# A change to a kernel

A Trainium2 kernel in raw Bass. Each change is traced through the code before it is run; then its result is given, and at the end why.

## The inputs

From the reference program:

~~~python
D_MODEL = 1024
BATCH = 1
SEQ = 256
DEPTH = 1
D_MIX = D_MODEL
D_CONV = D_MIX // 2
D_RET = D_MIX - D_CONV
N_RET_HEADS = 4
RET_HEAD_DIM = D_RET // N_RET_HEADS
CONV_WIDTH = 31
CHUNK = 128
D_FF = ((8 * D_MODEL // 3 + 255) // 256) * 256
D_PLE = 256
ROPE_BASE = 10000.0
EPS = 1e-6
D_IN = 2 * D_CONV + 4 * D_RET
DEPTH_2 = 2
GRID_W = 64
CTX_LEN = 256
N_MIXERS = 2
HEAD_DIM = 64
DA_HEADS = D_MODEL // (2 * HEAD_DIM)
NA_HEADS = D_MODEL // HEAD_DIM
NA_WIN_ROWS = 8
NA_WIN_COLS = 16
D_FF_2 = ((8 * D_MODEL + 3 * 256 - 1) // (3 * 256)) * 256
ROPE_THETA = 10000.0
Q_BLOCK = 128
_drawn_inputs = setup_inputs
def setup_inputs(seed=0):
    out = dict(first_inputs(seed))
    for name, value in second_inputs(seed + 1).items():
        if name != "x":
            out[name + "_2"] = value
    return out
def setup_inputs(seed=0):
    import zlib
    import numpy as np
    out = dict(_drawn_inputs(seed))
    spreads = {}
    factors = {'mix_pre_norm': 4.377,
     'conv_dw_b': 4.599,
     'conv_ln_w': 8.0,
     'conv_ln_b': 8.0,
     'mix_post_norm': 7.416,
     'ffn_pre_norm': 7.502,
     'ffn_post_norm': 8.0,
     'ple_post_norm': 8.0,
     'ada_b_2': 4.408,
     'norm_mix_2': 8.0,
     'norm_ffn_2': 5.067,
     'da_lambda_q1_2': 7.526,
     'da_lambda_k1_2': 8.0,
     'da_subln_2': 8.0,
     'na_rpb_2': 200.0,
     'norm_final_2': 23.274}
    for name, (base, spread) in spreads.items():
        noise = np.random.default_rng([zlib.crc32(name.encode()), seed]).standard_normal(out[name].shape)
        drawn = base * np.exp(spread * noise) if base else spread * noise
        out[name] = __import__('jax').numpy.asarray(drawn.astype(out[name].dtype))
    for name, factor in factors.items():
        out[name] = (out[name] * factor).astype(out[name].dtype)
    return out
~~~

## The kernel

This version passes the check below. Parts that the changes do not touch are left out, as marked.

~~~python
from contextlib import ExitStack
import numpy as np
import concourse.bass as bass
from concourse import mybir
F32 = mybir.dt.float32
F32R = mybir.dt.float32r
BF16 = mybir.dt.bfloat16
ALU = mybir.AluOpType
ACT = mybir.ActivationFunctionType
AX_X = mybir.AxisListType.X
P = 128
D = 1024
KT = D // P
SEQ = 256
NT = 2 * SEQ
# ... lines 16 to 19 left out
SLOTS = 4
# ... lines 21 to 27 left out
PHASES = [("in_u", 4), ("in_f", 6), ("in_v", 2), ("out", 4), ("pp", 1), ("gu", 22), ("dn", 12), ("pg", 4)]
for _l in range(2):
    PHASES += [(f"q{_l}", 4), (f"k{_l}", 4), (f"v{_l}", 4), (f"wo{_l}", 4), (f"gu{_l}", 22), (f"dn{_l}", 12)]
class Phase:
    def __init__(self, name, step0, steps, pair0):
        self.name, self.step0, self.steps, self.pair0 = name, step0, steps, pair0
        self.per_pair = 3 if name.startswith("dn") else 1
        self.body = 1 if name == "pp" else 2 * self.per_pair
        self.iters = steps // self.body
        self.pairs = 0 if name == "pp" else steps // self.per_pair
def plan():
    out, step, pair = {}, 0, 0
    for name, steps in PHASES:
        out[name] = ph = Phase(name, step, steps, pair)
        step += steps
        pair += ph.pairs
    return out, step
PH, STEPS = plan()
UNITS = 2 * STEPS
PP0 = 2 * PH["pp"].step0
PP_ROW = 2 * PH["pg"].step0 - 2
PP_BANKS = (0, 1, 0, 7)
Q0, QP0 = 2 * PH["q0"].step0, PH["q0"].pair0
CHUNKS, CHUNK = 4, 6
WOVEN = CHUNK * (CHUNKS - 1)
ATT0 = 3 * DA_H
def chunk_unit(n):
    j, m, half = n // CHUNK, n % CHUNK // 2, n % 2
    return Q0 + 8 * m + 2 * j + half
# ... lines 57 to 60 left out
SUMMED = {"post1": "out", "fpost1": "dn", "ple1": "pg", "f0": "wo0", "m1": "dn0", "f1": "wo1", "final": "dn1"}
# ... lines 62 to 75 left out
for _n, _per, _slots in (("gu", 1, 2), ("dn", 3, 3), ("gu0", 2, 2), ("dn0", 3, 2)):
    ADA_WOVEN[_n] = (_per, _slots, _at, _per * PH[_n].pairs)
    _at += _per * PH[_n].pairs
ADA_EARLY = ADA_WOVEN["gu0"][2]
# ... lines 80 to 97 left out
def build(nc, wall, wada, cond, xin, pin, par, tab, tab_ret, tab_rope, tab_mask, rpb, out):
    with ExitStack() as ctx:
# ... lines 100 to 126 left out
        h = sb("h", [P, KT, NT])
        xs_at = cursor[0]
        xh = sb("xh", [P, KT, NT], F32R)
        xl = sb("xl", [P, KT, NT], F32R)
        y = sb("y", [P, KT, NT])
        y_at = cursor[0] - 4 * KT * NT
        raw = sb("raw", [P, SLOTS, HALF, 256])
        wh = sb("wh", [P, SLOTS, HALF, 256], F32R)
        wl = sb("wl", [P, SLOTS, HALF, 256], F32R)
        rstd = sb("rstd", [P, SEQ])
        rcol = sb("rcol", [P, NT // P])
# ... lines 138 to 145 left out
        BIG = 4 * FT * NT * 2
# ... lines 147 to 149 left out
        sq = at("sq", [P, KT, NT], xs_at)
        fh = {SEQ: at("fh1", [P, FT, SEQ], big_at, F32R), NT: at("fh2", [P, FT, NT], big_at, F32R)}
        fl = {SEQ: at("fl1", [P, FT, SEQ], big_at + 4 * FT * SEQ, F32R),
              NT: at("fl2", [P, FT, NT], big_at + 4 * FT * NT, F32R)}
        sil = at("sil", [P, 2, NT], y_at)
        ft = at("ft", [P, 2, NT], y_at + 8 * NT)
# ... lines 156 to 179 left out
        qk = r.take("qk", [P, 2, KT, NT])
        vv = r.take("vv", [P, 4, D])
        rope = r.take("rope", [P, 2, SEQ])
        qkr = r.take("qkr", [P, 2, 2, NT])
# ... lines 184 to 192 left out
        q1 = r.take("q1", [P, KT, SEQ])
        k1 = r.take("k1", [P, KT, NT])
        v1 = r.take("v1", [P, 4, D])
# ... lines 196 to 198 left out
        qks = r.take("qks", [P, 2, SEQ + NT])
# ... lines 200 to 203 left out
        landed = [S(f"landed{k}") for k in range(SLOTS)]
# ... lines 205 to 221 left out
        def ada_slot(name, s):
            return ada_late[:, s, :] if name in ("gu0", "dn0") else ada[:, s, :]
        rstd_ps, sums_ps, acc_ps = ps[:, 4, :], ps[:, 7, 0:NT // P], ps[:, 7, SEQ:NT]
        conv_ps = ps[:, 6:8, :].rearrange("p a (b c) -> p (a b) c", b=2)
        def par_ap(name, a=0, n=None):
            o, w = PAT[name]
            n = w - a if n is None else n
            return prm[:, o + a:o + a + n]
        def run(eng, ph, body, peel=0):
            if ph.iters - peel > 1:
                with eng.Fori(0, ph.iters - peel) as i:
                    body(i)
            elif ph.iters - peel == 1:
                body(0)
            for i in range(ph.iters - peel, ph.iters):
                body(i)
        def pair_done(eng, ph, i, pair):
            eng.wait_ge(units_done, i * (2 * ph.body) + (2 * ph.step0 + 2 * ph.per_pair * (pair + 1) + SLOTS))
        def steps(eng, iters, per, depth, step):
            for w in range(per):
                step(0, w)
            with eng.Fori(1, iters) as i:
                for w in range(per):
                    step(i, w)
            for w in range(depth):
                step(iters, w)
        def live(i, w, iters, per):
            return not isinstance(i, int) or 0 <= i * per + w < iters * per
        def square_sums(name, n):
            if n == SEQ:
                return y[:, 5:7, SEQ:NT], y[:, 7, SEQ:NT]
# ... lines 253 to 256 left out
        class Link:
# ... lines 258 to 263 left out
            def steps(self, iters, per, depth, links, step):
                def counted(i, w):
                    if not isinstance(i, int):
# ... lines 267 to 270 left out
                    if not isinstance(i, int) and w == per - 1:
                        assert self.n == links, (self.n, links)
                        self.n, self.off = self.n0 + links * (iters - 1), 0
                steps(self.eng, iters, per, depth, counted)
        block = ctx.enter_context(nc.Block())
        @block.sync
        def _(sp):
            def load(u_, slot, at_=None):
                sp.wait_ge(lo_ready, u_ + 1)
                sp.dma_start(raw[:, slot, :, :], wall[u_ if at_ is None else at_, :, :, :]).then_inc(landed[slot], 16)
            def swap_halves(j):
                sp.wait_ge(bank_free, QP0 + 3 * j + 2 + 2)
                for b in range(4):
                    src, dst = slice(32 * b, 32 * b + 32), slice(32 * (b ^ 1), 32 * (b ^ 1) + 32)
                    for m in range(2):
                        sp.dma_start(sww[dst, m, 2 * j:2 * j + 2, :], qk[src, m, 2 * j:2 * j + 2, 0:SEQ]).then_inc(S("swap_in"), 16)
            def load_ada(name, i, s, moved=0):
                per, slots, a0, _ = ADA_WOVEN[name]
                n = 2 * per
                if s < slots and last_tenant(name, s) is not None:
                    sp.wait_ge(ada_used, last_tenant(name, s) + 1 + ADA_SLOTS)
                sp.wait_ge(ada_used, i * n + (a0 + s + 1 + ADA_SLOTS - slots))
                if name == "gu0" and s == 0:
                    sp.wait_ge(S("xl_ready"), XL_COUNT["f0"])
                row = ada_row(i * n + a0 + s) if isinstance(i, int) else i * n + (a0 + s + moved)
                sp.dma_start(ada_slot(name, s % slots), wada[row, :, :]).then_inc(ada_landed[s % slots], 16)
            def load_bias(t, rr, kr):
                src = bass.AP(rpb.tensor, (kr + 7 - 2 * t - rr) * 31 + 15 - 63, [[1, 64], [15 * 31, NA_H], [1, 64]])
                sp.dma_start(bias[64 * rr:64 * rr + 64, t, :, 64 * kr:64 * kr + 64], src).then_inc(S("bias_in"), 16)
            def stream(u0, u1, name=None):
                if name is None and u0 <= PP0 < u1:
                    stream(u0, PP0)
                    for half in range(2):
                        load(PP0 + half, (PP0 + half) % SLOTS, PP_ROW + half)
                    stream(PP0 + 2, u1)
                    return
                back = 2 if PP0 < u0 < 2 * PH["pg"].step0 else 0
                n = SLOTS if name is None else 4 * PH[name].per_pair
                a = 0 if name is None else 2 * ADA_WOVEN[name][0]
# ... lines 310 to 316 stand in the diff
                        for s_ in turn:
                            load_ada(name, i, s_, moved)
                ends = [0, (u1 - u0) // n]
                if name == "gu":
                    ends.insert(1, (2 * KT - ADA_WOVEN[name][2]) // a)
                if name == "dn":
# ... lines 323 to 328 stand in the diff
                                body(i, KT if name == "gu" and i0 else 0)
                for u_ in range(u0 + (u1 - u0) // n * n, u1):
                    load(u_, u_ % SLOTS, u_ - back)
            sp.dma_start(h[:, :, 0:SEQ], xin[:, :, 0:SEQ]).then_inc(S("x_in"), 16)
            sp.dma_start(csb[:], bass.AP(cond.tensor, 0, [[0, P], [D, 2], [1, D]])).then_inc(S("cond_in"), 16)
            for s in range(2):
                load(s, s)
            sp.dma_start(prm[:], par).then_inc(S("prm_in"), 16)
            sp.dma_start(ident[:], tab).then_inc(S("tab_in"), 16)
            sp.dma_start(dt_[:], tab_ret[:, 0:RET_H * 384].rearrange("p (a b) -> p a b", a=RET_H))\
                .then_inc(S("ret_in"), 16)
            sp.dma_start(rcs[:], tab_ret[:, RET_H * 384:].rearrange("p (a b) -> p a b", a=2))\
                .then_inc(S("ret_in"), 16)
            for u_ in range(2, 2 * PH["in_u"].steps):
                load(u_, u_ % SLOTS)
                if u_ >= 2:
                    load_ada("in_u", 0, u_ - 2)
            sp.dma_start(h[:, :, SEQ:NT], xin[:, :, SEQ:NT]).then_inc(S("ctx_in"), 16)
            at_ = 2 * PH["in_u"].steps
            for name in list(ADA_WOVEN)[1:]:
                if name == "gu0":
                    stream(at_, Q0)
                    for n in range(CHUNKS * CHUNK):
                        if n % CHUNK == 4 and n >= 10:
                            swap_halves((n - 10) // CHUNK)
                        load(Q0 + n, (Q0 + n) % SLOTS, chunk_unit(n))
                    at_ = Q0 + CHUNKS * CHUNK
                    for u_ in range(at_, at_ + 8):
                        if u_ == at_ + 4:
                            swap_halves(CHUNKS - 1)
                        load(u_, u_ % SLOTS)
                    at_ += 8
                if at_ < 2 * PH[name].step0:
                    stream(at_, 2 * PH[name].step0)
                at_ = 2 * (PH[name].step0 + PH[name].steps)
                stream(2 * PH[name].step0, at_, name)
            bias_unit = 2 * PH["q1"].step0 + SLOTS
            stream(at_, bias_unit)
            for n in range(16):
                load(bias_unit + n, (bias_unit + n) % SLOTS)
# ... lines 369 to 378 left out
        def _(pool):
            def low(u_, slot):
                pool.wait_ge(hi_ready, u_ + 1)
                nc.gpsimd.tensor_tensor(wl[:, slot, :, :], raw[:, slot, :, :], wh[:, slot, :, :].bitcast(F32),
                                        ALU.subtract).then_inc(lo_ready, 1)
            pool.sem_inc(lo_ready, SLOTS)
            nc.gpsimd.memset(eps[:], EPS).then_inc(S("consts"), 1)
            nc.gpsimd.memset(ones[:], 1.0).then_inc(S("consts"), 1)
            def lows(u0, u1):
                with pool.Fori(0, (u1 - u0) // SLOTS) as i:
                    for s in range(SLOTS):
                        low(i * SLOTS + (u0 + s), (u0 + s) % SLOTS)
                for u_ in range(u0 + (u1 - u0) // SLOTS * SLOTS, u1):
                    low(u_, u_ % SLOTS)
            ends = [Q0 + CHUNK, 2 * PH["wo1"].step0]
            first = 2 * PH["out"].step0
            lows(0, first)
# ... lines 396 to 410 left out
            gate0, ple0 = 2 * PH["gu"].step0, 2 * PH["pg"].step0
            lows(first, gate0 + 2)
# ... lines 413 to 415 left out
            lows(ple0 + 2, ends[0])
            def rotate(head):
# ... lines 418 to 428 left out
                nc.gpsimd.tensor_copy(qkr[:, hh, :, SEQ:NT], qk[:, :, hd, SEQ:NT]).then_inc(S("qkr_ready"), 1)
            pool.wait_ge(S("rope_in"), 16)
            for j in range(CHUNKS):
                for head in (2 * j, 2 * j + 1):
                    u_ = Q0 + CHUNK * (j + 1) + head % 2
                    low(u_, u_ % SLOTS)
                    rotate(head)
                if j < CHUNKS - 1:
                    for u_ in range(Q0 + CHUNK * (j + 1) + 2, Q0 + CHUNK * (j + 2)):
                        low(u_, u_ % SLOTS)
            lows(Q0 + CHUNK * CHUNKS + 2, ends[1])
            pool.wait_ge(bank_free, PH["v1"].pair0 + 2)
            with pool.Fori(0, KT // 2) as i:
                for b in range(2):
                    pool.wait_ge(S("ns_ready"), i * 4 + (2 * b + 2))
                    kt = bass.ds(i * 2 + b, 1)
                    nc.gpsimd.tensor_copy(qks[:, b, 0:SEQ], q1[:, kt, :].rearrange("p a b -> p (a b)"))
                    nc.gpsimd.tensor_copy(qks[:, b, SEQ:], k1[:, kt, :].rearrange("p a b -> p (a b)")).then_inc(S("qks_ready"), 1)
            lows(ends[1], UNITS)
        @block.scalar
        def _(act):
            def high(u_, n, slot):
                act.wait_ge(landed[slot], n * 16)
                act.wait_ge(units_done, u_ + 1)
                nc.scalar.activation(wh[:, slot, :, :], raw[:, slot, :, :], ACT.Copy).then_inc(hi_ready, 1)
            def high_step(ph, i, j):
                for half in range(2):
                    c = 2 * (ph.step0 + j + 1) + half
# ... lines 457 to 462 stand in the diff
                        high_step(ph, i, j)
                run(act, ph, body, peel)
            preloads = [0]
            def preload(func):
                if preloads[0]:
                    act.wait_ge(S("preloaded"), preloads[0])
                nc.scalar.activation(idle[:], eps[:], func).then_inc(S("preloaded"), 1)
                preloads[0] += 1
            def root(name, n, t0=0):
                act.wait_ge(S("sum_ready"), NORMS.index(name) + 1)
                nc.scalar.activation(rcol[:, t0 // P:n // P], sums(name)[:, t0 // P:n // P], ACT.Sqrt, scale=1.0 / D,
                                     bias=eps[:, 0:1]).then_inc(S("root_ready"), 1)
            def square_pair(ph, name, n, p, src=None):
                m = list(SUMMED).index(name)
                new = square_sums(name, n)[0]
                if p:
                    act.wait_ge(S("acc_ready"), 3 * m + p)
                if src is None:
                    pair_done(act, ph, 0, p)
                    src = pair_banks(p % 2, n)
                elif n == NT and p == 3:
                    for o in range(2):
                        if o == 0:
                            act.wait_ge(S("tile_ready"), 1 + (name == "m1"))
                        else:
                            act.wait_ge(bank_free, ph.pair0 + p + 3)
                        nc.scalar.activation(new[:, o, :], src[:, 2 * p + o, 0:n], ACT.Square).then_inc(S("sq_new"), 1)
                    return
# ... lines 491 to 493 left out
                nc.scalar.activation(new, src, ACT.Square).then_inc(S("sq_new"), 2)
            def stream_summed(ph, name, n, src=None):
                preload(ACT.Sqrt)
                for j in range(ph.steps):
                    high_step(ph, 0, j)
                    if name == "post1" and j == 0:
                        act.wait_ge(S("p_in"), 16)
                        nc.scalar.activation(pth[:], ptf[:], ACT.Copy).then_inc(S("p_hi"), 1)
                    if j and j % ph.per_pair == 0:
                        square_pair(ph, name, n, j // ph.per_pair - 1, src)
                ahead = [PP0 + 2 + half for half in range(2)] if name == "post1" else []
                for u_ in ahead[:1]:
                    high(u_, u_ // SLOTS + 1, u_ % SLOTS)
                square_pair(ph, name, n, 3, src)
                root(name, n)
                for u_ in ahead[1:]:
                    high(u_, u_ // SLOTS + 1, u_ % SLOTS)
            def norm(name, src, n, h_count=None, t0=0):
                preload(ACT.Sqrt)
                for k in range(KT):
                    if h_count is not None:
                        act.wait_ge(S("h_ready"), h_count + k + 1)
                    nc.scalar.activation(sq[:, k, t0:n], src[:, k, t0:n], ACT.Square).then_inc(S("sq_ready"), 1)
                root(name, n, t0)
            def split(sem, count0, src, n, scale=None, between=None):
                for k in range(KT):
                    if between and k in between:
                        between[k](k // 2)
# ... lines 522 to 529 stand in the diff
                        nc.scalar.activation(xh[:, k, t], y[:, k, t], ACT.Identity,
                                             bias=mod[:, l, section(l, shift) + k, c:c + 1]).then_inc(S("xh_ready"), 1)
            act.sem_inc(S("ne_ready"), 4)
            act.wait_ge(S("x_in"), 16)
            for k in range(KT):
                nc.scalar.activation(sq[:, k, 0:SEQ], h[:, k, 0:SEQ], ACT.Square).then_inc(S("sq_ready"), 1)
            act.wait_ge(S("cond_in"), 16)
            nc.scalar.activation(csb[:], csb[:], ACT.Silu).then_inc(S("cond_ready"), 1)
            act.wait_ge(S("consts"), 2)
            preload(ACT.Sqrt)
            root("pre1", SEQ)
            for u_ in range(2):
                high(u_, 1, u_)
            split("xr_ready", 0, y, SEQ, par_ap("mix_pre"))
            def condition_to(banks):
                for c in range(2):
                    nc.scalar.activation(banks[c], csb[:, c, :].rearrange("p (a b) -> p a b", a=2), ACT.Copy)\
                        .then_inc(S("cond_psum"), 1)
            act.wait_ge(S("cond_ready"), 1)
            condition_to(csb_ps)
            def take(ph, i, j, dst, src, func):
                pair_done(act, ph, i, j)
                act.wait_ge(bank_free, i * 2 + (ph.pair0 + j + 2))
                settled(act)
                nc.scalar.activation(dst, src, func).then_inc(bank_free, 1)
            for j in range(2):
                high_step(PH["in_u"], 0, j)
                if j == 0:
                    preload(ACT.Sigmoid)
                take(PH["in_u"], 0, j, u[:, 2 * j:2 * j + 2, :], pair_banks(j, SEQ), ACT.Sigmoid)
            for j in range(2):
                high_step(PH["in_u"], 1, j)
            def take_qkg(i):
                gate = isinstance(i, int)
                if gate:
                    act.wait_ge(bank_free, PH["in_f"].pair0 + 4 + 2)
                    for half in range(2):
                        a, b = slice(64 * half, 64 * half + 64), slice(64 - 64 * half, 128 - 64 * half)
                        act.dma_start(sw[a, :, :], u[b, 4:12, :]).then_inc(S("ret_swap"), 16)
                for j in range(2):
                    high_step(PH["in_f"], i, j)
                    take(PH["in_f"], i, j, u[:, bass.ds(i * 4 + (2 * j + 4), 2), :], pair_banks(j, SEQ),
                         ACT.Silu if gate else ACT.Copy)
                    if gate:
                        act.wait_ge(S("ctx_in"), 16)
                        for k in range(4 * j, 4 * j + 4):
                            nc.scalar.activation(sq[:, k, SEQ:NT], h[:, k, SEQ:NT], ACT.Square).then_inc(S("sq_ready"), 1)
            run(act, PH["in_f"], take_qkg, peel=1)
            for j in range(2):
                high_step(PH["in_v"], 0, j)
# ... lines 580 to 584 left out
            root("c0", NT, SEQ)
# ... lines 586 to 589 left out
                .then_inc(S("ret_sq"), 1)
            act.wait_ge(S("ret_ssq"), 1)
            nc.scalar.activation(ssq[:], ssq[:], ACT.Sqrt, scale=1.0 / P, bias=eps[:, 0:1]).then_inc(S("ret_root"), 1)
            act.wait_ge(S("ln_sum"), 2)
            nc.scalar.activation(rstd[:, 0:SEQ], ps[:, 5, 0:SEQ], ACT.Sqrt, scale=1.0 / 512, bias=eps[:, 0:1])\
                .then_inc(S("ln_root"), 1)
            preload(ACT.Silu)
            act.wait_ge(S("ln_scaled"), 1)
            for c in range(CONV_T):
                nc.scalar.activation(mix[:, c, :], cy[:, c, :], ACT.Silu, scale=par_ap("ln_w", c, 1),
                                     bias=par_ap("ln_b", c, 1)).then_inc(S("mix_conv"), 1)
                act.wait_ge(S("mix_conv"), c + 1)
                nc.scalar.activation(xh[:, c, 0:SEQ], mix[:, c, :], ACT.Copy).then_inc(S("xh_ready"), 1)
            act.wait_ge(S("mix_ret"), 1)
            for c in range(CONV_T, KT):
                nc.scalar.activation(xh[:, c, 0:SEQ], mix[:, c, :], ACT.Copy).then_inc(S("xh_ready"), 1)
            act.wait_ge(S("ret_on"), 1)
            act.wait_ge(S("ln_root"), 1)
            condition_to(csb_ps)
            act.dma_start(ptf[:], pin).then_inc(S("p_in"), 16)
            def take_pp(pair):
                if pair < 3:
                    act.wait_ge(S("pp_ready"), pair + 1)
                else:
                    act.wait_ge(units_done, PP0 + 2 + SLOTS)
                nc.scalar.activation(ppo[:, 2 * pair:2 * pair + 2, :],
                                     ps[:, PP_BANKS[pair], :].rearrange("p (a b) -> p a b", a=2), ACT.Copy).then_inc(S("pp_taken"), 1)
            stream_summed(PH["out"], "post1", SEQ)
# ... lines 618 to 628 stand in the diff
                        act.wait_ge(bank_free, i * 2 + (ph.pair0 + j + 3))
# ... lines 630 to 644 stand in the diff
            square_pair(ph, "ple1", SEQ, 3, ppo)
            preload(ACT.Sqrt)
            root("ple1", SEQ)
# ... lines 648 to 661 stand in the diff
                    def exps(w):
                        q, k3, r6, b = w % 2, w % 3, w % 6, 4 - 4 * set_of(w)
                        act.wait_ge(S("s_max"), w + 1)
                        if w >= 2:
                            act.wait_ge(S("pt_psum"), w - 1)
                        for m in range(2):
                            for t in range(1 if k3 < 2 else 2):
                                c = slice(0, 512) if k3 < 2 else slice(t * 256, t * 256 + 256)
                                nc.scalar.activation(e2[:, q, m, c], ps[:, b + m, c], ACT.Exp, scale=0.125,
                                                     bias=sm[:, r6, 2 * t + m:2 * t + m + 1],
                                                     accum_out=sm[:, r6, 4 + 2 * t + m:5 + 2 * t + m])\
                                    .then_inc(S("e_ready"), 2 if k3 < 2 else 1)
                    def probs(w):
                        q, b = w % 2, 6 - 4 * set_of(w)
                        act.wait_ge(S("pt_psum"), w + 1)
                        if w >= 2:
                            act.wait_ge(S("pv_done"), w - 1)
                        nc.scalar.activation(pt[:, q, :, :], ps[:, b, :].rearrange("p (a b) -> p a b", a=4), ACT.Copy)\
                            .then_inc(S("pt_ready"), 1)
                    def take_o(w):
                        head, k3, r6, b = w // 3, w % 3, w % 6, 7 - 4 * set_of(w)
                        act.wait_ge(S("pv_done"), w + 1)
                        for t in range(1 if k3 < 2 else 2):
                            settled(act)
                            ins = nc.scalar.activation(qk[:, 0, head, (k3 + t) * P:(k3 + t) * P + P], ps[:, b, t * P:t * P + P],
                                                       ACT.Copy, scale=sm[:, r6, 8 + 2 * t:9 + 2 * t])
                        ins.then_inc(S("o_taken"), 1)
                    for w in range(WOVEN):
# ... lines 690 to 694 left out
                        u_ = Q0 + CHUNK + 2 + w
                        high(u_, u_ // SLOTS + 1, u_ % SLOTS)
# ... lines 697 to 713 left out
                                                 ps[:, b + 2 * (t % 2), :].rearrange("p (a b) -> p a b", a=4), ACT.Copy,
                                                 scale=par_ap("subln")).then_inc(S("oh_ready"), 1)
                else:
                    def nprobs(v):
                        for m in range(2):
                            act.wait_ge(S("npt_psum"), v * 2 + (m + 5))
                            act.wait_ge(S("npv_done"), v + 2)
                            nc.scalar.activation(pt1[:, m, :, :], ps[:, 4 + m, :].rearrange("p (a b) -> p a b", a=4), ACT.Copy)\
                                .then_inc(S("npt_ready"), 1)
                    act.wait_ge(bank_free, PH["wo1"].pair0 + 2)
                    def step(i, w):
                        if live(i, w - 2, KT // 2, 4):
                            nprobs(i * 4 + (w - 2))
                        if live(i, w, KT // 2, 4):
                            q = w % 2
                            act.wait_ge(S("npt_psum"), i * 8 + (2 * w + 2))
                            act.wait_ge(S("ns_max"), i * 4 + (w + 1))
                            for m in range(2):
                                nc.scalar.activation(e1[:, q, m, :], ps[:, 2 * q + m, :], ACT.Exp, bias=sm1[:, w, 2 + m:3 + m],
                                                     accum_out=sm1[:, w, 4 + m:5 + m]).then_inc(S("ne_ready"), 1)
                    steps(act, KT // 2, 4, 2, step)
                    for t in range(2):
                        for b in range(2):
                            act.wait_ge(S("no_t"), 2 * t + b + 1)
                            nc.scalar.activation(xh[:, 4 * b:4 * b + 4, t * P:t * P + P].rearrange("p a (r c) -> p a r c", c=64),
                                                 ps[:, b + 2 * t, :].rearrange("p (a r c) -> p a r c", a=4, c=64)[:, :, :, ::-1],
                                                 ACT.Copy)\
# ... lines 741 to 747 stand in the diff
                stream_summed(PH[f"dn{l}"], ("m1", "final")[l], n, h)
        @block.tensor
        def _(pe):
            def unit_ready(ph, i, j, half):
                c = 2 * (ph.step0 + j) + half
                pe.wait_ge(lo_ready, i * (2 * ph.body) + (c + 1 + SLOTS))
                return c % SLOTS
            def banks_ready(ph, i, pair):
                pe.wait_ge(bank_free, i * 2 + (ph.pair0 + pair + 1))
            def three(o, wa, wb, xa, xb, start, stop):
                nc.tensor.matmul(o, wa, xa, start=start, stop=False, skip_group_check=True)
                nc.tensor.matmul(o, wa, xb, start=False, stop=False, skip_group_check=True)
                return nc.tensor.matmul(o, wb, xa, start=False, stop=stop, skip_group_check=True)
            def features(ph, n, a=xh, b=xl, ktiles=KT, fresh=None, wide=False):
                def body(i):
                    for j in range(ph.body):
                        pair = j // ph.per_pair
                        if j % ph.per_pair == 0:
                            banks_ready(ph, i, pair)
                        for half in range(2):
                            slot = unit_ready(ph, i, j, half)
                            k0 = 2 * HALF * (j % ph.per_pair) + HALF * half
                            for o in range(2):
                                c = slice(o * P, o * P + P)
                                for kk in range(min(HALF, ktiles - k0)):
                                    k = k0 + kk
                                    if fresh and o == 0 and pair == 0:
                                        sem, n0, each = fresh
                                        pe.wait_ge(S(sem), n0 + each * (k + 1))
                                    mm = three(tile_bank(pair, o, n, wide), wh[:, slot, kk, c], wl[:, slot, kk, c],
                                               a[:, k, 0:n], b[:, k, 0:n], k == 0 and (n == NT or wide or o == 0), k == ktiles - 1)
                            mm.then_inc(units_done, 1)
                run(pe, ph, body)
            def tokens(ph, tiles):
                def body(i):
                    for j in range(2):
                        banks_ready(ph, i, j)
                        for half in range(2):
                            slot = unit_ready(ph, i, j, half)
                            for t in range(tiles):
                                o = ps[:, 2 * j + t // 2, (t % 2) * 256:(t % 2) * 256 + 256]
                                for kk in range(HALF):
                                    k = HALF * half + kk
                                    xa, xb = xh[:, k, t * P:t * P + P], xl[:, k, t * P:t * P + P]
                                    s0, s1_ = k == 0 and t % 2 == 0, k == KT - 1
                                    nc.tensor.matmul(o, xa, wh[:, slot, kk, :], start=s0, stop=False, skip_group_check=True)
                                    nc.tensor.matmul(o, xb, wh[:, slot, kk, :], start=False, stop=False, skip_group_check=True)
                                    mm = nc.tensor.matmul(o, xa, wl[:, slot, kk, :], start=False, stop=s1_,
                                                          skip_group_check=True)
                            mm.then_inc(units_done, 1)
                run(pe, ph, body)
# ... lines 799 to 802 left out
            def norm_sum(name, n, t0=0, waiting=(0, 0, 0)):
# ... lines 804 to 807 left out
                def column(part, first, last):
                    for t in tokens_:
                        mm = nc.tensor.matmul(sums(name)[:, t:t + 1], part[:, t * P:t * P + P], ones[:, 0:1],
                                              start=first and t == tokens_[0], stop=last, skip_group_check=True)
# ... lines 812 to 839 left out
            pe.sem_inc(units_done, SLOTS)
# ... lines 841 to 849 left out
            norm_sum("c0", NT, SEQ)
# ... lines 851 to 899 left out
            slots = [unit_ready(PH["pp"], 0, 0, half) for half in range(2)]
# ... lines 901 to 909 left out
            features(PH["gu"], SEQ, fresh=("xl_ready", 2 * KT, 1))
            features(PH["dn"], SEQ, fh[SEQ], fl[SEQ], FT, fresh=("f_lo", 2, 1))
            norm_sum("fpost1", SEQ, waiting=(8, 3, 24))
            features(PH["pg"], SEQ, fresh=("xl_ready", 3 * KT, 1))
            norm_sum("ple1", SEQ, waiting=(12, 3, 14))
            for l in range(2):
                n = NT if l == 0 else SEQ
                norm_sum(f"m{l}", NT if l else SEQ, waiting=(6 if l else 1, 3, 26))
                if l == 1:
                    features(PH["q1"], n, fresh=("xl_ready", XL_COUNT["m1"] - 2 * KT, 2), wide=True)
                    features(PH["k1"], NT)
                    tokens(PH["v1"], 4)
                    pe.wait_ge(bank_free, PH["wo1"].pair0 + 2)
                if l == 0:
                    def project(n, part):
                        pair, m, half = n // 2, n % CHUNK // 2, n % 2
                        slot, b = (Q0 + n) % SLOTS, 2 * (pair % 2)
                        if part == 0:
                            if half == 0:
                                pe.wait_ge(bank_free, QP0 + pair + 1)
                            pe.wait_ge(lo_ready, Q0 + n + 1 + SLOTS)
                        if m < 2:
                            c = slice(part * P, part * P + P)
                            for kk in range(HALF):
                                k = HALF * half + kk
# ... lines 935 to 938 left out
                        else:
                            for t in range(2 * part, 2 * part + 2):
                                o = ps[:, b + part, (t % 2) * 256:(t % 2) * 256 + 256]
                                for kk in range(HALF):
                                    k = HALF * half + kk
# ... lines 944 to 951 left out
                    def reuse(w, sem, each):
                        if w == WOVEN + 1:
                            pe.wait_ge(bank_free, PH["wo0"].pair0 + 2)
                        elif w:
                            pe.wait_ge(S(sem), each * (w if w <= WOVEN else w - 1))
                    def scores(w):
# ... lines 958 to 961 left out
                        for m in range(2):
# ... lines 963 to 966 left out
                            else:
                                for t in range(2):
                                    mm = nc.tensor.matmul(ps[:, b + m, t * 256:t * 256 + 256],
                                                          qkr[rows, hh, 0, SEQ + t * P:SEQ + t * P + P],
                                                          qkr[rows, hh, 1, SEQ:NT], start=True, stop=True)
                        mm.then_inc(S("s_ready"), 1)
                    def turn(w):
# ... lines 974 to 990 left out
                    for u_ in range(CHUNK):
                        for part in range(2):
                            project(u_, part)
                    for w in range(WOVEN):
                        scores(w)
                        project(CHUNK + w, 0)
                        if w:
                            values(w - 1)
                        project(CHUNK + w, 1)
                        turn(w)
                    for w in range(WOVEN, ATT0 + 3):
# ... lines 1002 to 1005 left out
                        if WOVEN <= w - 2 < ATT0:
                            turn(w - 2)
# ... lines 1008 to 1021 left out
                else:
# ... lines 1023 to 1029 left out
                    def nvalues(v, tile, q):
                        pe.wait_ge(S("no_taken"), v + 1)
                        for m in range(2):
                            pe.wait_ge(S("npt_ready"), v * 2 + (m + 3))
                            for c in range(4):
                                mm = nc.tensor.matmul(ps[:, 6 + q, 64 * m:64 * m + 64], pt1[:, m, c, :],
                                                      v1[:, c, bass.ds(tile * P + 64 * m, 64)],
# ... lines 1037 to 1053 left out
                    steps(pe, KT // 2, 4, 3, step)
# ... lines 1055 to 1065 left out
                features(PH[f"gu{l}"], n, fresh=("xl_ready", XL_COUNT[f"f{l}"] - n // SEQ * KT, n // SEQ))
# ... lines 1067 to 1069 left out
        def _(dve):
# ... lines 1071 to 1087 left out
            def lagged(first, then, lag):
                for k in range(KT + lag):
                    if k < KT:
                        first(k)
# ... lines 1092 to 1117 left out
            def condition(ph, i, j):
# ... lines 1119 to 1121 left out
                late = ph.name in ("gu0", "dn0")
# ... lines 1123 to 1170 left out
            def add_squares(name, n, p):
                new, acc = square_sums(name, n)
                dve.wait_ge(S("sq_new"), 8 * list(SUMMED).index(name) + 2 * p + 2)
                if n == NT:
# ... lines 1175 to 1192 left out
            def take(ph, n, dst, falling=False, scale=1.0, wide=False):
                def body(i):
                    for j in range(2):
                        pair_done(dve, ph, i, j)
                        src, to = pair_banks(j, n, wide), dst[:, bass.ds(i * 4 + 2 * j, 2), 0:n]
                        if falling:
                            src = src.rearrange("p a (r c) -> p a r c", c=64)[:, :, :, ::-1]
                            to = to.rearrange("p a (r c) -> p a r c", c=64)
                        V.tensor_scalar(to, src, scale, None, ALU.mult).then_inc(bank_free, 1)
                run(dve, ph, body)
# ... lines 1203 to 1210 left out
            def take_tokens(ph, tiles, dst):
                def body(i):
                    for j in range(2):
                        condition(ph, i, j)
                        pair_done(dve, ph, i, j)
                        V.tensor_scalar(dst[:, :, bass.ds(i * 512 + 256 * j, 256)],
                                        ps[:, 2 * j:2 * j + tiles // 2, :].rearrange("p a (b c) -> p (a b) c", b=2),
                                        1.0, None, ALU.mult).then_inc(bank_free, 1)
                run(dve, ph, body)
            def take_gated(ph, n, l, w, norm):
                for p in range(4):
# ... lines 1222 to 1225 left out
                    for o in range(2):
# ... lines 1227 to 1232 left out
                        if n == NT and p == 3 and o == 0:
                            ins.then_inc(S("tile_ready"), 1)
                    ins.then_inc(bank_free, 1)
            def gate_up(ph, n, f0):
                def body(i):
                    for j in range(2):
                        condition(ph, i, j)
                        dve.wait_ge(S("f_lo"), i * 2 + (f0 + j + 1))
                        dve.wait_ge(S("silu_ready"), i * 2 + (f0 + j + 1))
                        V.tensor_tensor(ft[:, j, 0:n], sil[:, j, 0:n], tile_bank(j, 1, n), ALU.mult).then_inc(bank_free, 1)
                        dve.wait_ge(S("f_hi"), i * 2 + (f0 + j + 1))
                        f1 = bass.ds(i * 2 + j, 1)
                        V.tensor_tensor(fl[n][:, f1, :].rearrange("p a b -> p (a b)"), ft[:, j, 0:n],
                                        fh[n][:, f1, :].rearrange("p a b -> p (a b)").bitcast(F32),
                                        ALU.subtract).then_inc(S("f_lo"), 1)
                run(dve, ph, body)
# ... lines 1249 to 1263 left out
            with dve.Fori(1, CONV_W - 1) as i:
# ... lines 1265 to 1305 left out
            recip("c0", NT, SEQ)
# ... lines 1307 to 1316 left out
            gate_up(PH["gu"], SEQ, 0)
# ... lines 1318 to 1331 left out
            for l in range(2):
                n = NT if l == 0 else SEQ
                if l:
                    modulation(1, range(6))
                recip(f"m{l}", NT if l else SEQ)
                modulate(l, 0, NT)
                if l == 0:
                    def take_pair(pair):
                        j, m, b = pair // 3, pair % 3, 2 * (pair % 2)
                        dve.wait_ge(units_done, Q0 + 2 * pair + 2 + SLOTS)
# ... lines 1342 to 1381 left out
                    for pair in range(CHUNK // 2):
# ... lines 1383 to 1390 left out
                    for w in range(WOVEN, ATT0 + 5):
# ... lines 1392 to 1396 left out
                        elif w <= ATT0:
# ... lines 1398 to 1416 left out
                else:
                    take(PH["q1"], SEQ, q1, falling=True, scale=0.125, wide=True)
                    take(PH["k1"], NT, k1)
# ... lines 1420 to 1424 left out
                    take_tokens(PH["v1"], 4, v1)
# ... lines 1426 to 1446 left out
                    link.steps(KT // 2, 4, 4, 12, step)
# ... lines 1448 to 1457 left out
                gate_up(PH[f"gu{l}"], n, FT * (l + 1))
# ... lines 1459 to 1478 left out
def shape_tables():
# ... lines 1480 to 1496 left out
    half = np.concatenate([ar, ac, ar, ac])
    sign = np.where(np.arange(64) < 32, -1, 1)[:, None]
    rope_ = np.zeros((P, 2, SEQ), f)
    rope_[:, 0] = np.tile(np.cos(half), (2, 1))
    rope_[:, 1] = np.tile(np.sin(half) * sign, (2, 1))
# ... lines 1502 to 1509 left out
def kernel(**inputs):
# ... lines 1511 to 1519 left out
    for l in range(2):
# ... lines 1521 to 1525 left out
        gu = g["ffn_w_gate_up_2"][l]
        parts += [gate_up_tiles(gu[:, :FF], gu[:, FF:]), down_tiles(g["ffn_w_down_2"][l])]
# ... lines 1528 to 1555 left out
~~~

## The check

Each version is built for the chip and then run in the instruction-level simulator with its race detector on. The run must end, and the outputs must be finite and agree with the reference within bounds. A version can fail by a data race, a semaphore race, a deadlock, NaN or inf, wrong values, a read of memory that it has not written, or a refusal by the build. The simulator fills memory that was never written with NaN and refuses most reads of bytes that still belong to an earlier tile.

## Change 1, to the kernel above

~~~diff
--- before.py
+++ after.py
@@ -310,7 +310,9 @@
                 def body(i, moved):
                     for s in range(n):
                         load(i * n + (u0 + s), (u0 + s) % SLOTS, i * n + (u0 + s - back))
-                        if name == "gu0":
+                        if name == "gu0" and isinstance(i, int):
+                            turn = ((), (), (), (0, 1, 2, 3))[s]
+                        elif name == "gu0":
                             turn = ((), (0,), (1,), (2, 3))[s]
                         else:
                             turn = range(s * a // n, (s + 1) * a // n)
@@ -323,6 +325,9 @@
                     for i in range(ends[1]):
                         body(i, 0)
                 else:
+                    if name == "gu0":
+                        body(0, 0)
+                        ends[0] = 1
                     for i0, i1 in zip(ends, ends[1:]):
                         if i1 > i0:
                             with sp.Fori(i0, i1) as i:
@@ -457,6 +462,13 @@
                     if isinstance(i, int) and c + 2 * ph.body * i >= UNITS:
                         return
                     high(i * (2 * ph.body) + c, i * (2 * ph.body // SLOTS) + (c // SLOTS + 1), c % SLOTS)
+            def second_step(ph, halves=(0, 1)):
+                for half in halves:
+                    u_ = 2 * (ph.step0 + 1) + half
+                    high(u_, u_ // SLOTS + 1, u_ % SLOTS)
+            def stream_after_second(ph):
+                for j in range(1, ph.steps):
+                    high_step(ph, 0, j)
             def stream_only(ph, peel=0):
                 def body(i):
                     for j in range(ph.body):
@@ -522,8 +534,12 @@
                     act.wait_ge(S(sem), count0 + k + 1)
                     nc.scalar.activation(xh[:, k, 0:n], src[:, k, 0:n], ACT.Copy,
                                          scale=1.0 if scale is None else scale[:, k:k + 1]).then_inc(S("xh_ready"), 1)
-            def split_shifted(count0, l, shift, n):
+            def split_shifted(count0, l, shift, n, ph):
+                if ph is not None:
+                    second_step(ph, (0,))
                 for k in range(KT):
+                    if k == 3 and ph is not None:
+                        second_step(ph, (1,))
                     act.wait_ge(S("xr_ready"), count0 + k + 1)
                     for c in range(n // SEQ):
                         t = slice(c * SEQ, c * SEQ + SEQ)
@@ -618,11 +634,13 @@
             take_pp(0)
             norm("fpre1", h, SEQ, 0)
             split("xr_ready", KT, y, SEQ, None, {2: take_pp, 4: take_pp})
+            second_step(PH["gu"])
             take_pp(3)
             def gate_up(ph, n, f0):
-                def body(i):
+                def body(i, first=False):
                     for j in range(2):
-                        high_step(ph, i, j)
+                        if j or not first:
+                            high_step(ph, i, j)
                         pair_done(act, ph, i, j)
                         act.wait_ge(S("f_lo"), i * 2 + (f0 + j + 1))
                         nc.scalar.activation(sil[:, j, 0:n], tile_bank(j, 0, n), ACT.Silu).then_inc(S("silu_ready"), 1)
@@ -630,15 +648,18 @@
                         settled(act)
                         nc.scalar.activation(fh[n][:, i * 2 + j, :], ft[:, j, 0:n], ACT.Copy).then_inc(S("f_hi"), 1)
                 preload(ACT.Silu)
-                run(act, ph, body)
+                body(0, True)
+                with act.Fori(1, ph.iters) as i:
+                    body(i)
             gate_up(PH["gu"], SEQ, 0)
             stream_summed(PH["dn"], "fpost1", SEQ)
+            second_step(PH["pg"])
             split("h_ready", KT, h, SEQ)
             ph = PH["pg"]
             preload(ACT.Sigmoid)
             for p in range(4):
-                high_step(ph, 0, p)
                 if p:
+                    high_step(ph, 0, p)
                     square_pair(ph, "ple1", SEQ, p - 1, ppo)
                 pair_done(act, ph, 0, p)
                 nc.scalar.activation(pair_banks(p % 2, SEQ), pair_banks(p % 2, SEQ), ACT.Sigmoid).then_inc(S("sigm_ready"), 1)
@@ -648,14 +669,16 @@
             act.dma_start(rope[:], tab_rope).then_inc(S("rope_in"), 16)
             for l in range(2):
                 if l == 0:
+                    second_step(PH["q0"])
                     norm("m0", h, SEQ, 2 * KT)
-                split_shifted((2 + 2 * l) * KT, l, 0, NT)
+                split_shifted((2 + 2 * l) * KT, l, 0, NT, PH["q1"] if l else None)
                 if l == 0:
                     preload(ACT.Exp)
-                    for u_ in range(Q0 + 2, Q0 + CHUNK + 2):
+                    for u_ in range(Q0 + 4, Q0 + CHUNK + 2):
                         high(u_, u_ // SLOTS + 1, u_ % SLOTS)
                 else:
-                    for name in ("q1", "k1", "v1"):
+                    stream_after_second(PH["q1"])
+                    for name in ("k1", "v1"):
                         stream_only(PH[name])
                     preload(ACT.Exp)
                 if l == 0:
@@ -741,7 +764,7 @@
                                 .then_inc(S("oh_ready"), 1)
                 n = NT if l == 0 else SEQ
                 stream_summed(PH[f"wo{l}"], f"f{l}", n, h)
-                split_shifted((3 + 2 * l) * KT, l, 3, n)
+                split_shifted((3 + 2 * l) * KT, l, 3, n, PH[f"gu{l}"])
                 if l == 0:
                     condition_to(csb_late)
                 gate_up(PH[f"gu{l}"], n, FT * (l + 1))
~~~

### Trace

1. The hunks, in order.
 - Sync `stream.body`: for `gu0` with an integer `i`, the adaLN loads move to `((), (), (), (0, 1, 2, 3))`.
 - Sync `stream`: `gu0` runs `body(0, 0)` unrolled and the Fori starts at 1.
 - Scalar: new `second_step` and `stream_after_second`, which touch `wh`, `raw`, `landed`, `units_done`, `hi_ready`.
 - `split_shifted` gains `ph` and issues the second step's halves before k=0 and before k=3.
 - `second_step(PH["gu"])` goes between the fpre1 split and `take_pp(3)`; `gate_up` skips j=0 in its first trip and peels it.
 - `second_step(PH["pg"])` goes before the `h_ready` split; the p=0 step is dropped.
 - Layer loop: `second_step(PH["q0"])` before `norm("m0")`; the Q0 list starts at Q0+4; q1 uses `stream_after_second`; gu0 and gu1 pass `ph`.

2. Unit numbering. Steps: in_u 4, in_f 6, in_v 2, out 4, pp 1, gu 22, dn 12, pg 4. Step0: out 12, pp 16, gu 17, dn 39, pg 51, q0 55. Then k0 59, v0 63, wo0 67, gu0 71, dn0 93, q1 105, k1 109, v1 113, wo1 117, gu1 121, dn1 143. PP0=32, Q0=110. `high_step(ph,i,j)` handles units 2(step0+j+1)+half, one step ahead. `second_step` handles 2(step0+1)+half, which equals `high_step(ph,0,0)`. Its landed count is u_//4+1, identical to the old one.

3. Is any unit converted twice or skipped? For gu, units 36,37 come from `second_step`, and the peeled trip skips j=0 and does j=1 (38,39). Trips 1..10 follow with body 2: iters = 22/2 = 11, trips 0 to 10. The last trip's j=1 gives 2(17+22)=78,79, the first dn step. The order stays ascending. For pg, units 104,105 come early; p=1..3 give 106..111. For q0, 112,113 come early, then Q0+4=114 to 117. The old list was 112..117, so the set matches. For q1, 212,213 come early, and j=1..3 give 214..219. For gu0, 144,145; for gu1, 244,245. All sets match.

4. Does `high` advance in an order that the pool can follow? `low` waits `hi_ready` at u_+1, and both sequences ascend. The first units of each phase (34,35 for gu) come from the preceding stage. For gu those are the `ahead` units PP0+2 and PP0+3 in `stream_summed("post1")`. `stream_summed("out")` with j=3 handles 2·16=32,33. So 34,35 then 36,37: consecutive.

5. `high` for u_ waits `units_done` at u_+1. `units_done` is preset to SLOTS=4, so this means unit u_-4 is done. For gu's 36: `units_done` ≥ 37 means 33 units complete, units 0..32, the first pp half. For 37: unit 33 complete. Scalar waits here before `take_pp(3)`. Does the tensor engine need `take_pp(3)` to finish units 32,33? `take_pp(3)` itself waits `units_done` at PP0+2+4=38, meaning 34 units done, and 37's wait is 38 as well. The wait is the same as the following one. `PP_BANKS=(0,1,0,7)`: pp pair 2 reuses bank 0 and may need `pp_taken` from `take_pp(0)`, which is issued before the norm; pairs 1 and 2 are taken in the split at k=2 and 4. All precede `second_step`. The increments of PE's pp are in omitted lines, but `take_pp(3)`'s equal wait was already met there.

6. Does 36's slot data land? Slot 0 load 36 in sync waits `lo_ready` ≥ 37, meaning unit 32's low done, issued by the pool in order. Pool `lows(first, gate0+2)` covers up to unit 35, then omitted lines 413-415 until `lows(ple0+2, ...)`. Unit 32's low needs hi 32 only. Closed.

7. pg: `second_step` waits units 100, 101 done, in dn (units 78..101). The dn stream ends with j=11 giving units 102,103, then `square_pair(3)` waits `pair_done` for pair 3, `units_done` at 2·39+6·4+4=106, so units up to 101 are done. That covers 105's need of 106. Already met.

8. q0: `second_step` of 112,113 needs units 108,109 done: pg's last step (102..109). `square_pair(ph,"ple1",SEQ,3,ppo)` and `root("ple1")` precede it. Pair 3 of pg: the p=3 `pair_done` waits 2·51+2·4+4=114, covering 113+1. Satisfied. The sync load of 112 (slot 0) needs low 108. Pool `lows(ple0+2, 116)` provides it.

9. q1: `second_step((0,))` runs at `split_shifted` start: unit 212 waits 213, unit 208 done; 213 waits 209 done. dn0 units are 186..209. `stream_summed(dn0)`'s `square_pair(3)` with n==NT waits `tile_ready` and `bank_free` for pair 3, following its completion; root waits all sums. So 209 is done. The `h` source path does not depend on this. Loads: unit 212 in `stream(at_, bias_unit)`, bias_unit = 214, from 210. Its load waits `lo_ready` 213, low of 208. Low 208 needs hi 208, done by j=10. Does a sync load before 212 wait on something later in scalar? dn0's last adaLN loads precede 210; they wait `ada_used`, raised by DVE `condition` during dn0, and the woven tail is consumed by the vector in dn0 or before `modulation(1, range(6))`, which precedes `modulate`. DVE's adaLN work does not wait on `xh_ready` of m1. The old stream already needed units 210,211 landed in j=11, behind those same loads.

10. gu0 is different. `second_step` of 144 is issued before `split_shifted` k=0, and 145 before k=3. Units 142,143 come from wo0's j=3. Loads of gu0: s=0 is unit 142, s=1 143, s=2 144, s=3 145. With the old turn, `load_ada(0)` followed s=1 and blocked 144. `load_ada("gu0", i, 0)` waits `S("xl_ready")` at `XL_COUNT["f0"]`, which needs all of f0's xl, hence all of the `xh_ready` that scalar makes in `split_shifted`. That would deadlock: 144's load behind a wait for scalar, scalar waiting for 144. The new turn places every adaLN load of trip 0 after s=3, so 142..145 load first. The Fori trip 1 loads unit 146 after the adaLN ones. Closed by `turn = ((), (), (), (0, 1, 2, 3))[s]`.

11. Is `isinstance(i, int)` true in `body(0, 0)`? Yes. In `load_ada` an integer `i` takes `ada_row(i * n + a0 + s)`, which the dn unroll also uses; the Fori path uses `i*n + a0+s+moved`. Does `ada_row` agree at gu0, moved 0? `ada_row` is in the omitted lines 80-97. Rows a0: the in_u part takes some, gu moves by KT after a threshold `2*KT - a0` rows. dn passes moved=0 with `ada_row` throughout, and the remap appears to concern the gu boundary and dn's tail. The `ADA_EARLY` = gu0's a0 constant could also lie inside it. The first eight... in_u loads units-2 for u_ 2..7, s 0..5 with a0 presumably 0. gu has 22 pairs·1=22, so dn a0 and gu0 a0 follow. gu0 under the old Fori used rows equal to index; the printed lines do not give `ada_row`.

12. Slots: the `ada_used` waits: `s < slots` with `last_tenant` now hold per s in trip 0: for s=0,1 `last_tenant("gu0", s)`. The condition `s < slots` is unchanged, and so are the waits. With integers, the wait `i*n + (a0+s+1+ADA_SLOTS-slots)` is identical for i=0.
   s=2,3 wait for `ada_used` of rows a0+0, a0+1, which DVE consumes in gu0 `condition`. Sync stalls there before loading 146. DVE `condition(PH["gu0"], 0, 0)` consumes its two rows first in `gate_up`, before any wait on f_lo or silu. Does this consumption need PE or scalar progress that needs unit 146? It needs `condition_to(csb_late)`, issued by scalar after `split_shifted`, without a new weight wait. Previously rows 2,3 also followed s=3 at the same place, so 146 sat behind the same waits. Closed.

13. Does scalar's stall before k=0 in gu0 have another cycle? Unit 144 load waits low of 140 (`lo_ready` 145); hi 140 was in wo0's j=2; `units_done` 145 means unit 140 done, and 146 means unit 141, the last of wo0. `square_pair(3)` waited for it already through `bank_free` and `root`. PE's `features(PH["gu0"])` waits `xl_ready` then proceeds. Pool low 144 waits hi 144 only. For gu1: 244 needs 240 done; wo1 is 234..241, all done by root. Its sync loads have no adaLN.

14. Peeled `gate_up`: `fh[n][:, i * 2 + j, :]` with i=0 gives integer index 0/1, then `fh` slice as [P, n]. Legal. `pair_done(act, ph, 0, j)` gives constants. `settled(act)` is a helper in the omitted lines, called in both static and loop code such as `take` (static in in_u). Fori(1, 11) is used with `high_step` start i≥1: c = 2(step0+j+1)+half plus 4i. Landed counts i·1+c//4+1. Consistent. In the last gu1 trip the unit after is dn1's first, below UNITS.

15. `split_shifted` for layer 0, m0 passes None, so no repeat of q0. Activation-table use: `preload` bookkeeping is unaffected, since Copy is used by `high`. Does writing `wh` early race with PE reads? `high` still waits `units_done` for u_-4 before overwriting the slot; the pool's read of `wh` in slot is ordered by PE's wait on `lo_ready`.
 Early `fh` conflict: `fh` shares bytes at big_at, untouched by the weights. Closed.

16. Weighing. The riskiest access is gu0's unit 144 behind sync's `xl_ready` wait; the moved adaLN turn closes it. The remaining doubt is `ada_row` against the loop's plain index in trip 0, whose definition is omitted. By the Fori path the row equals its index wherever moved is 0, and the helper serves the static calls with a remap that likely lies before gu0. The forecast is a pass.

Verdict before the run: it passes the check (chance of passing: 84 in 100).

### Result

The version passed the check. It also gave the right result on a Trainium2 chip.

## Why change 1 passed

A near version deadlocked:

~~~text
DeadlockException: Deadlock detected!
simulate(): machine quiescent with 53 timeline(s) still parked — deadlock:
  core 0 I-10043: parked on SemWait { wait: SyncWait { sync_type: semaphore, id: 120, ant_name: Some("xl_ready"), wait_mode: sem_ge_imm, wait_value: Some(64), wait_reg: None }, receive_overhead_ns: 0 }
  core 0 I-1183: parked on SemWait { wait: SyncWait { sync_type: semaphore, id: 104, ant_name: Some("hi_ready"), wait_mode: sem_ge_reg, wait_value: None, wait_reg: Some("Pool_tmp_1180") }, receive_overhead_ns: 35 }
[cut]
~~~

From that version to this one:

~~~diff
--- before.py
+++ after.py
@@ -311,5 +311,7 @@
                     for s in range(n):
                         load(i * n + (u0 + s), (u0 + s) % SLOTS, i * n + (u0 + s - back))
-                        if name == "gu0":
+                        if name == "gu0" and isinstance(i, int):
+                            turn = ((), (), (), (0, 1, 2, 3))[s]
+                        elif name == "gu0":
                             turn = ((), (0,), (1,), (2, 3))[s]
                         else:
@@ -324,4 +326,7 @@
                         body(i, 0)
                 else:
+                    if name == "gu0":
+                        body(0, 0)
+                        ends[0] = 1
                     for i0, i1 in zip(ends, ends[1:]):
                         if i1 > i0:
~~~

The tightest place is the scalar queue at `gu0`. `second_step(ph, (0,))` now converts unit 144 before the first `xh_ready` of f0, so 144 must land without any f0 output. The old turn issues `load_ada("gu0", 0, 0)` right after unit 143. That call waits for `XL_COUNT["f0"]`. The message shows 64, and the printed `fresh` bases fit it: 8 + 8 + 8 + 8 + 16 + 16 for pre1, the `mix` split before `out`, fpre1's 16 to 24, pg's 24 to 32, m0 and f0.

The passing version peels trip 0 with `body(0, 0)`. It uses `turn = ((), (), (), (0, 1, 2, 3))[s]`, so loads 142 to 145 precede that wait. Scalar can convert 144, and 145 before `k == 3`, and finish the split. The last `xl` then follows, and sync goes on.

The near version lacks exactly these lines and stops with a wait on `xl_ready` for 64, likely sync's. Scalar then waits for `landed[0]`, which only load 144 can raise. The Pool wait on `hi_ready` fits `low` behind that missing conversion. The message names neither engine for the first wait nor the unit.

The deciding rule comes from the code: each queue issues in order, and no wait may precede the load that its own producer needs.

The trace in hindsight. The forecast was right. Step 10 decided it: it found the cycle of sync's `xl_ready` wait, load 144 and the split, and the turn that opens it. The near run bears that out. 

Step 11 rested on the left-out `ada_row`, and its claim about the remap was a guess. The pass settles that doubt for these inputs. Step 12 leaned on the left-out body of `condition` and on `last_tenant`. Step 13 took gu1's loads to carry no adaLN rows, though that part of the sync stream is left out. Step 14 took `settled` as usable in both paths. The pass shows that none of these broke the run.

To carry over. When a weight conversion is moved ahead of the work that produces a phase's input, check that no wait on that input stands before the matching load in the loading queue, including waits attached to other loads woven between.
